# A change to a kernel

A Trainium2 kernel in Tile for eight cores. Each change is traced through the code before it is run; then its result is given, and at the end why.

## The inputs

From the reference program:

~~~python
D_MODEL = 2048
BATCH = 1
SEQ = 256
DEPTH = 1
CHUNK = 64
N_META = 16
D_MIX = D_MODEL
D_POOL = D_MIX // 2
POOL_WINDOWS = (2, 4, 8, 16)
N_POOL_GROUPS = len(POOL_WINDOWS)
POOL_GROUP = D_POOL // N_POOL_GROUPS
D_ATT = D_MIX - D_POOL
HEAD_DIM = 128
N_HEADS = D_ATT // HEAD_DIM
D_IN = D_POOL + 3 * D_ATT + N_HEADS
D_FF = ((8 * D_MODEL // 3 + 255) // 256) * 256
Q_BLOCK = 128
EPS = 1e-6
kernel_name = "hymba_pool_fox_macaron_block"
_drawn_inputs = setup_float32
def setup_float32(seed: int = 0) -> dict:
    key = jax.random.key(0)
    ks = jax.random.split(key, 20)
    f32 = jnp.float32
    def nrm(k, shape, s):
        return jax.random.normal(k, shape, f32) * s
    def gain(k, shape):
        return 1.0 + 0.05 * jax.random.normal(k, shape, f32)
    return {
        "x": jax.random.normal(ks[0], (BATCH, SEQ, D_MODEL), f32),
        "meta_tokens": nrm(ks[1], (N_META, D_MODEL), 1.0),
        "ffn1_norm": gain(ks[2], (DEPTH, D_MODEL)),
        "ffn1_w_gate": nrm(ks[3], (DEPTH, D_MODEL, D_FF), D_MODEL ** -0.5),
        "ffn1_w_up": nrm(ks[4], (DEPTH, D_MODEL, D_FF), D_MODEL ** -0.5),
        "ffn1_w_down": nrm(ks[5], (DEPTH, D_FF, D_MODEL), D_FF ** -0.5),
        "mix_norm": gain(ks[6], (DEPTH, D_MODEL)),
        "w_in": nrm(ks[7], (DEPTH, D_MODEL, D_IN), D_MODEL ** -0.5),
        "b_forget": jax.random.uniform(ks[8], (DEPTH, N_HEADS), f32, minval=1.0, maxval=5.0),
        "q_norm": gain(ks[9], (DEPTH, HEAD_DIM)),
        "k_norm": gain(ks[10], (DEPTH, HEAD_DIM)),
        "pool_w": nrm(ks[11], (DEPTH, N_POOL_GROUPS, POOL_GROUP, POOL_GROUP), POOL_GROUP ** -0.5),
        "pool_scale": 1.0 + 0.1 * jax.random.normal(ks[12], (DEPTH, D_POOL), f32),
        "w_out": nrm(ks[13], (DEPTH, D_MIX, D_MODEL), D_MIX ** -0.5),
        "ffn2_norm": gain(ks[14], (DEPTH, D_MODEL)),
        "ffn2_w_gate": nrm(ks[15], (DEPTH, D_MODEL, D_FF), D_MODEL ** -0.5),
        "ffn2_w_up": nrm(ks[16], (DEPTH, D_MODEL, D_FF), D_MODEL ** -0.5),
        "ffn2_w_down": nrm(ks[17], (DEPTH, D_FF, D_MODEL), D_FF ** -0.5),
    }
def setup_float32(seed=0):
    import zlib
    import numpy as np
    out = dict(_drawn_inputs(seed))
    spreads = {}
    factors = {'q_norm': 6.121, 'k_norm': 6.045, 'ffn2_norm': 3.357}
    for name, (base, spread) in spreads.items():
        noise = np.random.default_rng([zlib.crc32(name.encode()), seed]).standard_normal(out[name].shape)
        drawn = base * np.exp(spread * noise) if base else spread * noise
        out[name] = __import__('jax').numpy.asarray(drawn.astype(out[name].dtype))
    for name, factor in factors.items():
        out[name] = (out[name] * factor).astype(out[name].dtype)
    return out
def setup_inputs():
    return {k: jnp.asarray(v).astype(jnp.bfloat16) for k, v in setup_float32(0).items()}
~~~

## The kernel

This version passes the check below. Parts that the changes do not touch are left out, as marked.

~~~python
import ml_dtypes
import numpy as np
import concourse.bass as bass
import concourse.tile as tile
from concourse import masks, mybir
BF = mybir.dt.bfloat16
F32 = mybir.dt.float32
AF = mybir.ActivationFunctionType
OP = mybir.AluOpType
ET = mybir.EngineType
CORES = ("core_a", "core_b", "hbm")
GROUPS = [list(range(8))]
D = 2048
T = 272
NM = 16
S = 256
FF = 704
EPS = 1e-6
BIG = 1e30
KT = 16
HO = (0, 144)
HW = (144, 128)
LN_EXP = "natural_log_exp_and_others"
SILU = "silu_and_others"
def input_shard_spec():
    return {
        "ffn1_w_gate": (None, None, CORES),
        "ffn1_w_up": (None, None, CORES),
        "ffn1_w_down": (None, CORES, None),
        "ffn2_w_gate": (None, None, CORES),
        "ffn2_w_up": (None, None, CORES),
        "ffn2_w_down": (None, None, CORES),
        "w_out": (None, None, CORES),
    }
# ... lines 35 to 43 left out
    for core in range(8):
# ... lines 45 to 59 left out
def kernel(tc, ins, outs):
    nc = tc.nc
    with tc.manual_schedule(engines={ET.PE, ET.Activation, ET.DVE, ET.SP}):
        _body(tc, nc, ins, outs[0])
def _body(tc, nc, ins, out):
    pe, dve, act, pool, sp = nc.tensor, nc.vector, nc.scalar, nc.gpsimd, nc.sync
    pid = sp.partition_id()
# ... lines 67 to 70 left out
    SYNC = mybir.DependencyInfo(mybir.DependencyClass.Sync, mybir.DependencyReason.DATA)
    last = []
    def wload(o, i, after=None, depth=3, q=None):
        x = (q or sp).dma_start(out=o, in_=i)
        if depth and len(last) >= depth:
            tc.add_manual_dep(x.ins, last[-depth].ins.name, SYNC, reason="pace")
        if after is not None:
            tc.add_manual_dep(x.ins, after.ins.name, SYNC, reason="turn")
        last.append(x)
    def sload(o, i):
        sp.dma_start(out=o, in_=i)
# ... lines 82 to 86 left out
    ):
        xrow = sb.tile([128, 2, D], BF, name="xrow", tag="late")
        xmeta = sb.tile([16, D], BF, name="xmeta", tag="lateh")
        nrm = sb.tile([16, 128], BF, name="nrm")
        xv = ins["x"][0].rearrange("(b p) d -> p b d", p=128)
        def load_x(c, q=None):
            cs = slice(c * 512, c * 512 + 512)
            wload(xrow[:, :, cs], xv[:, :, cs], depth=0, q=q)
# ... lines 95 to 98 left out
        hidr = sb.tile([128, 40 * S], BF, name="hidr")
        warm = hidr[:, 0:512]
        dve.memset(warm, 0.0)
        ident = sb.tile([128, 128], BF, name="ident")
        masks.make_identity(nc, ident[:])
        ident = ident[:]
        ones = sb.tile([128, 128], BF, name="ones")
        dve.memset(ones[:], 1.0)
        onesf = sb.tile([128, 128], F32, name="onesf")
        dve.memset(onesf[:], 1.0)
        epst = sb.tile([128, 1], F32, name="epst")
        dve.memset(epst[:], EPS)
        eps2 = sb.tile([128, 1], F32, name="eps2")
        dve.memset(eps2[:], EPS * EPS)
        ssq = sb.tile([128, 11], F32, name="ssq")
        dve.memset(ssq[:], 0.0)
        wf = sb.tile([128, 2, 9], BF, name="wf")
        dve.memset(wf[:], 0.0)
        sq1 = sb.tile([128, 9], BF, name="sq1")
        dve.memset(sq1[:], 0.0)
        dve.memset(sq1[:, 8:9], 1.0)
        gu = {}
        def gu_tiles(n):
            gu[n] = [sb.tile([128, 4, 2 * FF], BF, name=f"{n}_gu{c}", tag=f"wgu{c}") for c in range(4)]
            g = ins[n + "_w_gate"][0].rearrange("(k p) f -> p k f", p=128)
            u = ins[n + "_w_up"][0].rearrange("(k p) f -> p k f", p=128)
            return g, u
        g1_, u1_ = gu_tiles("ffn1")
        def load_gu(n, gv, uv, c, grp, depth):
            t = gu[n][c]
            kd = slice(c * 4, c * 4 + 4)
            if grp == 0:
                wload(t[:, :, 320:FF], gv[:, kd, 320:FF], depth=depth)
                wload(t[:, :, FF + 320 :], uv[:, kd, 320:FF], depth=depth)
            else:
                wload(t[:, :, FF : FF + 320], uv[:, kd, 0:320], depth=depth)
                wload(t[:, :, 0:320], gv[:, kd, 0:320], depth=depth)
        load_x(1)
        for kk in (slice(0, 2), slice(2, 4)):
            wload(gu["ffn1"][0][:, kk, 320:FF], g1_[:, kk, 320:FF], depth=0)
            wload(gu["ffn1"][0][:, kk, FF + 320 :], u1_[:, kk, 320:FF], depth=0)
        load_x(2)
        load_x(3)
        load_gu("ffn1", g1_, u1_, 1, 0, 0)
        for c in range(2, 4):
            load_gu("ffn1", g1_, u1_, c, 0, 0)
        for c in range(2):
            load_gu("ffn1", g1_, u1_, c, 1, 0)
        xsl = sb.tile([128, 2, 256], BF, name="xsl")
        xslm = sb.tile([16, 256], BF, name="xslm")
        sload(xsl[:], ins["x"][0, :, bass.ds(pid * 256, 256)].rearrange("(b p) d -> p b d", p=128))
        sload(xslm[:], ins["meta_tokens"][:, bass.ds(pid * 256, 256)])
        sload(wf[:, :, 0:8], ins["w_in"][0, bass.ds(pid * 256, 256), 4096:4104].rearrange("(m p) f -> p m f", p=128))
        for c in range(2, 4):
            load_gu("ffn1", g1_, u1_, c, 1, 0)
        rows = sb.tile([16, 128], BF, name="rows")
# ... lines 155 to 160 left out
        wd1 = sb.tile([128, 5, D], BF, name="wd1", tag="wd1")
        wd1h = sb.tile([64, D], BF, name="wd1h", tag="wd1h")
        wd1v = ins["ffn1_w_down"][0]
        wload(wd1h[:], wd1v[640:704])
        for j in (3, 4, 0, 1, 2):
            wload(wd1[:, j], wd1v[j * 128 : j * 128 + 128])
        def dn_tiles(n, tag):
            return (
                sb.tile([128, 5, 8, 256], BF, name=tag, tag=tag),
                sb.tile([64, 8, 256], BF, name=tag + "h", tag=tag + "h"),
            )
        def load_dn(n, tiles):
            w = ins[n + "_w_down"][0].rearrange("(r f) c -> f r c", r=8)
            for j in range(5):
                wload(tiles[0][:, j], w[j * 128 : j * 128 + 128])
            wload(tiles[1][:], w[640:704])
        bfr = sb.tile([1, 1], BF, name="bfr")
        sload(bfr[:], ins["b_forget"][:, bass.ds(pid, 1)])
        selt = sb.tile([72, 384], F32, name="selt")
        sload(selt[:], d_sel[bass.ds(pid, 1), :, :].rearrange("o p t -> p (o t)"))
        maskt = sb.tile([128, 144 + T], BF, name="maskt")
        sload(maskt[:], d_mask[:, :])
        bandt = sb.tile([128, 4, 128], BF, name="bandt")
        sload(bandt[:], d_band[bass.ds(pid, 1), :, :, :].rearrange("o p b t -> p (o b) t"))
        def warmup(n):
            for _ in range(n):
                p = ps.tile([128, 512], F32, name="pwarm", tag="acc")
                pe.matmul(p[:], warm[:, 0:128], warm, start=True, stop=True)
        warmup(6)
        gT = sb.tile([128, 16], F32, name="gT")
        p0 = pt.tile([128, 16], BF, name="p0", tag="t")
        pe.transpose(p0[:], nrm[:], ident[0:16, 0:16])
        dve.tensor_copy(gT[:], p0[:])
        xT = sb.tile([128, KT, T], BF, name="xT", tag="xT")
        p0 = pt.tile([128, KT, 16], BF, name="pmeta", tag="t")
        for k in range(KT):
            pe.transpose(p0[:, k, :], xmeta[:, k * 128 : k * 128 + 128], ident[0:16, 0:16])
        dve.tensor_tensor(xT[:, :, 0:16], p0[:], gT[:].unsqueeze(2).to_broadcast([128, KT, 16]), op=OP.mult)
        def trans_chunk(c, fill=0):
            for k in range(c * 4, c * 4 + 4):
                trans(k, fill)
        def trans(k, fill=0):
            if True:
                ks = slice(k * 128, k * 128 + 128)
                p = pt.tile([128, S], BF, name="ptx", tag="t")
                pe.transpose(p[:, 0:128], xrow[:, 0, ks], ident)
                pe.transpose(p[:, 128:256], xrow[:, 1, ks], ident)
                warmup(fill)
                if k % 2 == 0:
                    dve.tensor_scalar(xT[:, k, 16:], p[:], gT[:, k : k + 1], None, op0=OP.mult)
                else:
                    act.activation(xT[:, k, 16:], p[:], AF.Copy, scale=gT[:, k : k + 1])
        def gcol(i):
            return 640 if i < 0 else i * 128
        def ucol(i):
            return 768 + i * 128
        colA = [gcol(3), gcol(4), ucol(2), ucol(3), ucol(4)]
        accA = []
        def mm_chunk(c, ks=range(4)):
            for k in (c * 4 + i for i in ks):
                for i, col in enumerate(colA):
                    pe.matmul(accA[i][:], gu["ffn1"][c][:, k - c * 4, col : col + 128], xT[:, k, :], start=k == 0, stop=k == KT - 1)
        junk = sb.tile([128, D], BF, name="junk", tag="wo")
        def xsq(b, q):
            cs = slice(q * 512, q * 512 + 512)
            i = 3 + b * 4 + q
            act.activation(junk[:, cs], xrow[:, b, cs], AF.Square, accum_out=ssq[:, i : i + 1])
        trans_chunk(0, 1)
        trans_chunk(1, 0)
        accA += [ps.tile([128, T], F32, name=f"accA{i}", tag="acc") for i in range(5)]
        junk2 = sb.tile([16, D], BF, name="junk2", tag="pw")
        for k in range(8):
            mm_chunk(k // 4, (k % 4,))
            trans(k + 8)
            if k % 2:
                xsq(0, k // 2)
                xsq(1, k // 2)
            if k == 1:
                dve.scalar_tensor_tensor(junk2[:], xmeta[:], 1.0, xmeta[:], op0=OP.mult, op1=OP.mult, accum_out=ssq[0:16, 0:1])
        dve.tensor_reduce(ssq[:, 1:3], ssq[:, 3:11].rearrange("p (b q) -> p b q", q=4), axis=mybir.AxisListType.X, op=OP.add)
        mm_chunk(2)
        act.activation(ssq[:, 0:3], ssq[:, 0:3], AF.Ln, scale=1.0 / D, bias=epst[:, 0:1])
        act.activation(ssq[:, 0:3], ssq[:, 0:3], AF.Exp, scale=-0.5)
        act.preload_act_table_set(SILU)
        mm_chunk(3, range(0, 1))
        rb1 = sb.tile([128, T], F32, name="rb1")
        prb = pt.tile([128, T], F32, name="prb", tag="t")
        for col, n_, idx in ((0, 16, 0), (16, 128, 1), (144, 128, 2)):
            dg = wk.tile([128, 128], F32, name="dg", tag=("z", "rr", "sc")[idx], bufs=1)
            dve.tensor_scalar(dg[0:n_, 0:n_], ident[0:n_, 0:n_], ssq[0:n_, idx : idx + 1], None, op0=OP.mult)
            pe.matmul(prb[:, col : col + n_], onesf[0:n_, :], dg[0:n_, 0:n_], start=True, stop=True)
        dve.tensor_copy(rb1[:], prb[:])
        mm_chunk(3, range(1, 4))
        lo, hi = slice(0, 64), slice(64, 128)
        def proj(n, col, rhs, W, ks=range(KT), p=None):
            if p is None:
                p = ps.tile([128, W], F32, name="pgu", tag="acc")
            for k in ks:
                pe.matmul(p[:], gu[n][k // 4][:, k % 4, col : col + 128], rhs(k), start=k == ks_first, stop=k == ks_last)
            return p
        ks_first, ks_last = 0, KT - 1
        def sw(cc, dst, src, sem):
            inc = cc.remote_dma_broadcast_einops(dst, src, remote_sem=sem, repeat="R p f -> S p R f")
            cc.wait_inc(sem, inc, acquire=[dst])
            return cc.last_trigger
        hid = hidr[:].rearrange("p (j r t) -> p j r t", j=5, r=8)
        def xchg(side, h, m):
            o = side * 4352 + (m * 1152 if h == 0 else 2304 + m * 1024)
            return hidr[:, o : o + 8 * HW[h]].rearrange("p (r t) -> p r t", r=8)
        hgA = sb.tile([128, 2, 8, 144], BF, name="hgA")
        hgB = sb.tile([128, 2, 8, 128], BF, name="hgB")
        hgh = (hgA, hgB)
        stA = sb.tile([72, 144], F32, name="stA")
        stB = sb.tile([72, 128], F32, name="stB")
        sth = (stA, stB)
        class Glu:
            def __init__(self, cc, rb, W, off, sems, nm):
                self.cc, self.rb, self.W, self.off, self.sems, self.nm = cc, rb, W, off, sems, nm
                self.g = {}
                self.u = {}
                self.trig = None
            def _u(self, i):
                if i not in self.u:
                    self.u[i] = wk.tile([128, self.W], BF, name=f"u{self.nm}", tag="u", bufs=7)
                return self.u[i]
            def gate(self, i, p):
                self.g[i] = wk.tile([128, self.W], BF, name=f"g{self.nm}", tag="g", bufs=4)
                dve.tensor_tensor(self.g[i][:], p[:], self.rb[:], op=OP.mult)
            def up(self, i, p):
                dve.tensor_tensor(self._u(i)[hi], p[lo], self.rb[lo], op=OP.mult)
                dve.tensor_tensor(self._u(i + 1)[lo], p[hi], self.rb[hi], op=OP.mult)
            def mixed(self, p):
                self.g[5] = wk.tile([128, self.W], BF, name=f"gh{self.nm}", tag="gh", bufs=2)
                dve.tensor_tensor(self.g[5][lo], p[lo], self.rb[lo], op=OP.mult)
                dve.tensor_tensor(self._u(0)[lo], p[hi], self.rb[hi], op=OP.mult)
            def make(self, i, o):
                n_ = 128 if i < 5 else 64
                s1 = wk.tile([128, self.W], BF, name="s1", tag="s1")
                act.activation(s1[0:n_], self.g[i][0:n_], AF.Silu)
                dve.tensor_tensor(o[0:n_], s1[0:n_], self.u[i][0:n_], op=OP.mult)
            def send(self, i):
                n_ = 128 if i < 5 else 64
                hm = wk.tile([128, self.W], BF, name="hm", tag="hm", bufs=3)
                self.make(i, hm)
                cs = slice(self.off, self.off + self.W)
                dst = hid[:, i, :, cs] if i < 5 else hidh[:, :, cs]
                self.trig = sw(self.cc, dst, hm[0:n_], self.sems[i])
        h0T = sb.tile([128, 2, T], BF, name="h0T")
        hgain = sb.tile([128, 2, T], F32, name="hgain")
        h1T = sb.tile([128, 2, T], F32, name="h1T")
        hgs = sb.tile([128, 2, T], BF, name="hgs")
        sqs = sb.tile([128, 2, T], BF, name="sqs")
        gc = sb.tile([128, 16], F32, name="gc")
        gqk = sb.tile([128, 1], F32, name="gqk")
        bcol = sb.tile([128, 1], F32, name="bcol")
        wi = sb.tile([128, 4, KT, 128], BF, name="wi", tag="late")
        wid = ins["w_in"][0].rearrange("(k p) f -> p k f", p=128)
        hm1 = sb.tile([128, 6, T], BF, name="hm1")
        with tc.collective(replica_groups=GROUPS, shared_outs=[hidr[:], hgA[:], hgB[:], stA[:], stB[:]], sems=12) as cc:
            sems = cc.sems
            x1 = lambda k: xT[:, k, :]
            G = Glu(cc, rb1, T, 0, None, "1")
# ... lines 323 to 328 left out
            G.make(4, hm1[:, 4, :])
            G.mixed(proj("ffn1", gcol(-1), x1, T))
            G.make(5, hm1[:, 5, :])
            G.up(0, proj("ffn1", ucol(0), x1, T))
            G.gate(0, proj("ffn1", gcol(0), x1, T))
            G.make(0, hm1[:, 0, :])
            for m in range(2):
                ms = slice(m * 128, m * 128 + 128)
                p = pt.tile([128, T], BF, name="ptx", tag="t")
# ... lines 338 to 347 left out
            pw = sb.tile([128, 4, 2, 256], BF, name="pw", tag="pw")
            wload(pw[:], ins["pool_w"][0].rearrange("g (m p) c -> p g m c", p=128))
            wo = sb.tile([128, KT, 256], BF, name="wo", tag="wo")
# ... lines 351 to 353 left out
            for c, col in enumerate((1024, 2048, 3072, 0)):
                for kk in range(2):
                    k8 = slice(kk * 8, kk * 8 + 8)
                    wload(wi[:, c, k8], wid[:, k8, bass.ds(pid * 128 + col, 128)])
            p = pt.tile([128, 16], BF, name="pgc", tag="t")
            pe.transpose(p[:], rows[:], ident[0:16, 0:16])
            dve.tensor_copy(gc[:], p[:])
            ghalf = sb.tile([128, 2], F32, name="ghalf")
# ... lines 362 to 365 left out
            p = pt.tile([128, 1], F32, name="pb", tag="t")
            pe.matmul(p[:], ones[0:1, :], bfr[0:1, 0:1], start=True, stop=True)
            dve.tensor_copy(bcol[:], p[:])
            def down1(h, m, mid=None):
                W = HW[h]
                cs = slice(HO[h], HO[h] + W)
                nb = 3 if h == 0 else 4
                banks = [ps.tile([128, nb, W], F32, name=f"pd{h}{m}", tag="acc") for _ in range(0, 8, nb)]
                snd = xchg(0, h, m)
                full = (3, 4, 0, 1, 2)
                def one(d, j):
                    o = banks[d // nb][:, d % nb, :]
                    col = slice(d * 256 + m * 128, d * 256 + m * 128 + 128)
                    final = d % nb == nb - 1 or d == 7
                    if j < 5:
                        pe.matmul(o, wd1[:, j, col], hm1[:, j, cs], start=False, stop=final and j == full[-1])
                    else:
                        pe.matmul(o, wd1h[:, col], hm1[0:64, 5, cs], start=d % nb == 0, stop=False)
                def evac(b):
                    lo_, hi_ = b * nb, min(8, b * nb + nb)
                    src = banks[b][:, 0 : hi_ - lo_, :]
                    if b == 1:
                        act.copy(snd[:, lo_:hi_], src)
                    else:
                        dve.tensor_copy(snd[:, lo_:hi_], src)
                for d in range(8):
                    one(d, 5)
                if (h, m) == (0, 0):
                    for part in (full[0:4], full[4:]):
                        for d in range(8):
                            for j in part:
                                one(d, j)
                    for b in range(len(banks)):
                        evac(b)
                else:
                    for b in range(len(banks)):
                        for d in range(b * nb, min(8, b * nb + nb)):
                            for j in full:
                                one(d, j)
                        evac(b)
                        if b == 0 and mid is not None:
                            mid()
                sem = sems[2 * h + m]
                dst = xchg(1, h, m)
                inc = cc.remote_dma_broadcast_einops(dst, snd, remote_sem=sem, rearrange="R p S w -> S p R w")
                cc.wait_inc(sem, inc, acquire=[dst])
            def sum1(h, m):
                p = pt.tile([128, HW[h]], F32, name="psum1", tag="t")
                rcv = xchg(1, h, m)
                for r in range(8):
                    pe.matmul(p[:], ident, rcv[:, r, :], start=r == 0, stop=r == 7)
                return fin1(h, m, p)
            def fin1(h, m, p):
                cs = slice(HO[h], HO[h] + HW[h])
                dve.scalar_tensor_tensor(hgs[:, m, cs], p[:], ghalf[:, m : m + 1], hgain[:, m, cs], op0=OP.mult, op1=OP.add)
                tg = sw(cc, hgh[h][:, m], hgs[:, m, cs], sems[6 + 3 * h + m])
                dve.scalar_tensor_tensor(h1T[:, m, cs], p[:], 0.5, h0T[:, m, cs], op0=OP.mult, op1=OP.add)
                act.activation(sqs[:, m, cs], h1T[:, m, cs], AF.Square)
                dve.tensor_scalar(hgain[:, m, cs], h1T[:, m, cs], gc[:, 2 + m : 3 + m], None, op0=OP.mult)
                return tg
            def stat1(h):
                cs = slice(HO[h], HO[h] + HW[h])
                p = pt.tile([9, HW[h]], F32, name="pst", tag="t")
                for m in range(2):
                    pe.matmul(p[:], wf[:, m, :], hgs[:, m, cs], start=m == 0, stop=False)
                for m in range(2):
                    pe.matmul(p[:], sq1[:], sqs[:, m, cs], start=False, stop=m == 1)
                sts = wk.tile([9, HW[h]], F32, name="sts", tag="sts")
                act.copy(sts[:], p[:])
                inc = cc.remote_dma_broadcast_einops(sth[h][:], sts[:], remote_sem=sems[8 + 3 * h], repeat="R p f -> S (R p) f")
                cc.wait_inc(sems[8 + 3 * h], inc, acquire=[sth[h][:]])
                return cc.last_trigger
            pwT = sb.tile([128, 4, 2, 256], BF, name="pwT")
            def fold1():
                for b in range(2):
                    p = pt.tile([128, 2, 2, 256], BF, name="ppw", tag="t")
                    for g in range(2):
                        for dd in range(2):
                            for m in range(2):
                                pe.transpose(p[:, g, dd, m * 128 : m * 128 + 128], pw[:, 2 * b + g, m, dd * 128 : dd * 128 + 128], ident)
                    dve.tensor_tensor(
                        pwT[:, 2 * b : 2 * b + 2].rearrange("p g d c -> p (g d) c"), p[:].rearrange("p g d c -> p (g d) c"),
                        gc[:, 8 + 4 * b : 12 + 4 * b].unsqueeze(2).to_broadcast([128, 4, 256]), op=OP.mult,
                    )
            def fold2(g):
                p = ps.tile([128, 2, 256], F32, name="pfold", tag="acc")
                for m in range(2):
                    for dd in range(2):
                        pe.matmul(p[:, m, :], pwT[:, g, dd, m * 128 : m * 128 + 128], wo[:, 2 * g + dd, :], start=dd == 0, stop=dd == 1)
                act.copy(wo[:, 2 * g : 2 * g + 2, :], p[:])
            down1(0, 0)
            down1(0, 1)
            sum1(0, 0)
            down1(1, 0)
            fold1()
            sum1(0, 1)
            down1(1, 1, lambda: stat1(0))
            g2_, u2_ = gu_tiles("ffn2")
            def load_gu2(grp, depth, after=None):
                for c in range(4):
                    t = gu["ffn2"][c]
                    for h in range(2):
                        k2 = slice(h * 2, h * 2 + 2)
                        kd = slice(c * 4 + h * 2, c * 4 + h * 2 + 2)
                        if grp == 0:
                            wload(t[:, k2, 320:FF], g2_[:, kd, 320:FF], after, depth)
                            after = None
                            wload(t[:, k2, FF + 320 :], u2_[:, kd, 320:FF], depth=depth)
                        else:
                            wload(t[:, k2, FF : FF + 320], u2_[:, kd, 0:320], after, depth)
                            after = None
                            wload(t[:, k2, 0:320], g2_[:, kd, 0:320], depth=depth)
            zz = {}
            rb2 = {}
            kn = sb.tile([128, T], F32, name="kn")
            cum = sb.tile([128, T], F32, name="cum")
            vp = sb.tile([128, 3, 2, 128], BF, name="vp")
            ex = sb.tile([128, 64, 128], BF, name="ex", tag="wd1")
            mixr = ex[:, 0:32].rearrange("p (h c r) f -> p h c r f", h=2, c=2)
            h2g = ex[:, 32:64].rearrange("p (h m r) f -> p h m r f", h=2, m=2)
            st2 = sb.tile([8, 2, 128], F32, name="st2")
            def win(h, m, cs):
                if not zz:
                    pass
                for c in cs:
                    if (h, c // 2) not in zz:
                        zz[h, c // 2] = ps.tile([128, 2, HW[h]], F32, name=f"pz{h}{c}", tag="acc")
                    p = zz[h, c // 2]
                    for r in range(8):
                        pe.matmul(
                            p[:, c % 2, :], wi[:, c, 2 * r + m, :], hgh[h][:, m, r, :],
                            start=m == 0 and c % 2 == 0 and r == 0, stop=m == 1 and c % 2 == 1 and r == 7,
                        )
            def stats(h):
                W = HW[h]
                p = pt.tile([128, 2, W], F32, name="psel", tag="t")
                pe.matmul(p[:, 0, :], selt[:, 0:128], sth[h][:], start=True, stop=True)
                pe.matmul(p[:, 1, :], selt[:, 128:256], sth[h][:], start=True, stop=True)
                rb = sb.tile([128, W], F32, name=f"rb2{h}")
                act.activation(rb[:], p[:, 0, :], AF.Ln, scale=1.0 / D, bias=epst[:, 0:1])
                act.activation(rb[:], rb[:], AF.Exp, scale=-0.5)
                rb2[h] = rb
                fl = wk.tile([128, W], F32, name="fl", tag="fl", bufs=1)
                dve.tensor_tensor(fl[:], p[:, 1, :], rb[:], op=OP.mult)
                return fl
            def forget(h, fl):
                W = HW[h]
                cs = slice(HO[h], HO[h] + W)
                fa = wk.tile([128, W], F32, name="fa", tag="fa", bufs=1)
                act.activation(fa[:], fl[:], AF.Abs, bias=bcol[:, 0:1])
                act.activation(fa[:], fa[:], AF.Exp, scale=-1.0)
                act.activation(fa[:], fa[:], AF.Ln, bias=1.0)
                mn = wk.tile([128, W], F32, name="mn", tag="mn", bufs=1)
                dve.tensor_scalar(mn[:], fl[:], bcol[:, 0:1], 0.0, op0=OP.add, op1=OP.min)
                return mn, fa
            def forget2(h, mn, fa):
                W = HW[h]
                cs = slice(HO[h], HO[h] + W)
                dve.tensor_tensor(mn[:], mn[:], fa[:], op=OP.subtract)
                init = 0.0 if h == 0 else cum[:, 143:144]
                dve.tensor_tensor_scan(cum[:, cs], onesf[:, 0:1].to_broadcast([128, W]), mn[:], init, op0=OP.mult, op1=OP.add)
                nk = 144 if h == 0 else T
                mk = maskt[:, 0:144] if h == 0 else maskt[:, 144:]
                bias = sb.tile([128, nk], F32, name=f"bias{h}")
                dve.tensor_tensor(bias[:], cum[:, 0:nk], mk, op=OP.add)
                return bias
            def norm1(h):
                zs = wk.tile([128, 2, HW[h]], BF, name="zs", tag="zs")
                act.activation(zs[:], zz[h, 0][:], AF.Square)
                return zs
            def norm2(h, zs):
                W = HW[h]
                p = pt.tile([128, 2, W], F32, name="pn", tag="t")
                pe.matmul(p[:], selt[:, 256:384], sth[h][:].unsqueeze(1).to_broadcast([72, 2, W]), start=True, stop=False)
                pe.matmul(p[:], ones[:], zs[:], start=False, stop=True)
                rr = wk.tile([128, 2, W], F32, name="rr", tag="rr", bufs=1)
# ... lines 542 to 545 left out
                qn = sb.tile([128, 128], F32, name=f"qn{h}")
# ... lines 547 to 549 left out
            def vp1(h):
                W = HW[h]
                t = wk.tile([128, 2, W], BF, name="vpT", tag="vpT")
                dve.tensor_tensor(t[:], zz[h, 1][:], rb2[h][:].unsqueeze(1).to_broadcast([128, 2, W]), op=OP.mult)
                return t
            def vp2(h, t):
                p = pt.tile([128, 4, 128], BF, name="pvt", tag="t")
                for c in range(2):
                    pe.transpose(p[:, c, :], t[:, c, 0:128], ident)
                    if h == 0:
                        pe.transpose(p[0:16, 2 + c, :], t[:, c, 128:144], ident)
                act.copy(vp[:, 2 * h], p[:, 0:2])
                if h == 0:
                    act.copy(vp[0:16, 1], p[0:16, 2:4])
            def pooled(h):
                p = pt.tile([128, 128], F32, name="ppool", tag="t")
                if h == 0:
                    pe.matmul(p[:], vp[:, 0, 1, :], bandt[:, 0], start=True, stop=False)
                    pe.matmul(p[:], vp[0:16, 1, 1, :], bandt[0:16, 1], start=False, stop=True)
                else:
                    pe.matmul(p[:], vp[0:16, 1, 1, :], bandt[0:16, 2], start=True, stop=False)
                    pe.matmul(p[:], vp[:, 2, 1, :], bandt[:, 3], start=False, stop=True)
                po = wk.tile([128, 128], BF, name="pooled", tag="pooled")
                act.copy(po[:], p[:])
                sw(cc2, mixr[:, h, 0], po[:], s2[h])
            def score(h, qn, bias):
                nk = 144 if h == 0 else T
                p = pt.tile([128, nk], F32, name="pscore", tag="t")
                pe.matmul(p[:], qn[:], kn[:, 0:nk], start=True, stop=True)
                sc = wk.tile([128, T], F32, name="sc", tag="sc", bufs=1)
                mx = wk.tile([128, 1], F32, name="mx", tag="mx")
                dve.tensor_tensor_reduce(sc[:, 0:nk], p[:], bias[:], 1.0, 3e38, op0=OP.add, op1=OP.min, accum_out=mx[:])
                pr = wk.tile([128, T], F32, name="pr", tag="pr", bufs=1)
                sm = wk.tile([128, 1], F32, name="sm", tag="sm")
                act.activation(pr[:, 0:nk], sc[:, 0:nk], AF.Exp, bias=mx[:, 0:1], scale=-1.0, accum_out=sm[:, 0:1])
                dve.reciprocal(sm[:], sm[:])
                pb_ = wk.tile([128, T], BF, name="prb", tag="prb")
                dve.tensor_scalar(pb_[:, 0:nk], pr[:, 0:nk], sm[:, 0:1], None, op0=OP.mult)
                return pb_
            def probT(h, pb_):
                p = pt.tile([128, 3, 128], BF, name="ppt", tag="t")
                t = wk.tile([128, 3, 128], BF, name="prT", tag="prT")
                pe.transpose(p[:, 0, :], pb_[:, 0:128], ident)
                if h == 1:
                    pe.transpose(p[:, 1, :], pb_[:, 144:272], ident)
                pe.transpose(p[0:16, 2, :], pb_[:, 128:144], ident)
                dve.tensor_copy(t[:, 0 : 1 + h], p[:, 0 : 1 + h])
                act.copy(t[0:16, 2], p[0:16, 2])
                return t
            def attend(h, t):
                p = pt.tile([128, 128], F32, name="po", tag="t")
                pe.matmul(p[:], vp[:, 0, 0, :], t[:, 0], start=True, stop=False)
                if h == 1:
                    pe.matmul(p[:], vp[:, 2, 0, :], t[:, 1], start=False, stop=False)
                pe.matmul(p[:], vp[0:16, 1, 0, :], t[0:16, 2], start=False, stop=True)
                at = wk.tile([128, 128], BF, name="att", tag="att")
                dve.tensor_copy(at[:], p[:])
                return sw(cc2, mixr[:, h, 1], at[:], s2[2 + h])
            win(0, 0, range(4))
            sum1(1, 0)
            tgB = sum1(1, 1)
# ... lines 611 to 614 left out
            stat1(1)
            load_gu2(0, 3, tgB)
        hidh = sb.tile([64, 8, S], BF, name="hidh", tag="wd1h")
        fin = sb.tile([128, 2, 8, 256], BF, name="fin", tag="xT")
        with tc.collective(replica_groups=GROUPS, shared_outs=[ex[:], st2[:], hidr[:], hidh[:], fin[:]], sems=24) as cc2:
            s2, s3, cc3 = cc2.sems[0:10], cc2.sems[10:24], cc2
            h2T = sb.tile([128, 2, S], F32, name="h2T")
            h2s = sb.tile([128, 2, S], BF, name="h2s")
            sq2 = sb.tile([128, 2, S], BF, name="sq2")
            ph = {}
            rb3 = {}
            def wout(h, m, part):
                if part == 0:
                    ph[h, m] = ps.tile([128, 128], F32, name=f"ph{h}{m}", tag="acc")
                p = ph[h, m]
                for k in range(8):
                    src = mixr[:, h, part, k, :]
                    pe.matmul(p[:], wo[:, part * 8 + k, m * 128 : m * 128 + 128], src, start=part == 0 and k == 0, stop=part == 1 and k == 7)
            def fin2(h, m):
                cs = slice(h * 128, h * 128 + 128)
                c1 = slice(NM + h * 128, NM + h * 128 + 128)
                dve.scalar_tensor_tensor(h2s[:, m, cs], ph[h, m][:], gc[:, 2 + m : 3 + m], hgain[:, m, c1], op0=OP.mult, op1=OP.add)
                sw(cc2, h2g[:, h, m], h2s[:, m, cs], s2[4 + 3 * h + m])
                dve.tensor_tensor(h2T[:, m, cs], ph[h, m][:], h1T[:, m, c1], op=OP.add)
                act.activation(sq2[:, m, cs], h2T[:, m, cs], AF.Square)
            def stat2(h):
                cs = slice(h * 128, h * 128 + 128)
                p = pt.tile([1, 128], F32, name="pst2", tag="t")
                for m in range(2):
                    pe.matmul(p[:], ones[:, 0:1], sq2[:, m, cs], start=m == 0, stop=m == 1)
                sts = wk.tile([1, 128], F32, name="sts2", tag="sts2")
                act.copy(sts[:], p[:])
                inc = cc2.remote_dma_broadcast_einops(st2[:, h], sts[:], remote_sem=s2[6 + 3 * h], repeat="R p f -> S (R p) f")
                cc2.wait_inc(s2[6 + 3 * h], inc, acquire=[st2[:, h]])
            def rstd3(h):
                rb = sb.tile([128, 128], F32, name=f"rb3{h}")
                p = pt.tile([128, 128], F32, name="prs2", tag="t")
                pe.matmul(p[:], onesf[0:8, :], st2[:, h], start=True, stop=True)
                act.activation(rb[:], p[:], AF.Ln, scale=1.0 / D, bias=epst[:, 0:1])
                act.activation(rb[:], rb[:], AF.Exp, scale=-0.5)
                rb3[h] = rb
# ... lines 656 to 659 left out
            def ffn2a(h, part):
                if h not in acc2:
                    b0 = ps.tile([128, 4, 128], F32, name="pgu", tag="acc")
                    b1 = ps.tile([128, 128], F32, name="pgu", tag="acc")
                    acc2[h] = [b0[:, i, :] for i in range(4)] + [b1[:]]
                for k in part:
                    for i, (kind, t) in enumerate(cols2):
                        col = gcol(t) if kind == "g" else ucol(t)
                        pe.matmul(
                            acc2[h][i], gu["ffn2"][k // 4][:, k % 4, col : col + 128], h2g[:, h, k % 2, k // 2, :],
                            start=k == order[0] and i in (0, 4), stop=k == order[-1] and i in (3, 4),
                        )
            GL = {}
            def ffn2b(h):
                GL[h] = G = Glu(cc3, rb3[h], 128, h * 128, s3[6 * h : 6 * h + 6], "2")
                for p, (kind, i) in zip(acc2[h], cols2):
                    (G.gate if kind == "g" else G.up)(i, p)
                    if kind == "u" and i > 2:
                        G.send(i)
# ... lines 679 to 723 left out
            identf = sb.tile([128, 128], F32, name="identf")
            dve.tensor_copy(identf[:], ident)
            h2n = sb.tile([128, 2, 256], F32, name="h2n")
            def resid(h):
                p = pt.tile([128, 256], F32, name="ph2", tag="t")
                for m in range(2):
                    pe.transpose(p[:, m * 128 : m * 128 + 128], h2T[:, m, h * 128 : h * 128 + 128], identf[:])
                act.copy(h2n[:, h, :], p[:])
# ... lines 732 to 737 left out
            for h in range(2):
                xs = lambda k: h2g[:, h, k % 2, k // 2, :]
                G = GL[h]
# ... lines 741 to 747 left out
                resid(h)
            def down2(h, js, p):
                bs = slice(h * 128, h * 128 + 128)
                for j in js:
                    for r in range(8):
                        if j < 5:
                            pe.matmul(p[:], hid[:, j, r, bs], wd2[0][:, j, r, :], start=j == 3 and r == 0, stop=j == 2 and r == 7)
                        else:
                            pe.matmul(p[:], hidh[:, r, bs], wd2[1][:, r, :], start=False, stop=False)
            for h in range(2):
                p = ps.tile([128, 256], F32, name="pd2", tag="acc")
                down2(h, (3, 4, 5, 0, 1, 2), p)
                fo = wk.tile([128, 256], BF, name="fo", tag="fo")
                dve.scalar_tensor_tensor(fo[:], p[:], 0.5, h2n[:, h, :], op0=OP.mult, op1=OP.add)
                sw(cc3, fin[:, h], fo[:], s3[12 + h])
                sp.dma_start(out=out[0, h * 128 : h * 128 + 128, :], in_=fin[:, h].rearrange("p r f -> p (r f)"))
~~~

## The check

Each version is built for the chip and then run in the instruction-level simulator with its race detector on. The run must end, and the outputs must be finite and agree with the reference within bounds. A version can fail by a data race, a semaphore race, a deadlock, NaN or inf, wrong values, a read of memory that it has not written, or a refusal by the build. The simulator fills memory that was never written with NaN and refuses most reads of bytes that still belong to an earlier tile. Tile gives a tile its slot at its first write; tiles of one tag take their slots in the order in which the code first writes them, while other ready work may be reordered; a deadlock over slots is found when the kernel is built.

## Change 1, to the kernel above

~~~diff
--- before.py
+++ after.py
@@ -110,7 +110,7 @@
         dve.memset(epst[:], EPS)
         eps2 = sb.tile([128, 1], F32, name="eps2")
         dve.memset(eps2[:], EPS * EPS)
-        ssq = sb.tile([128, 11], F32, name="ssq")
+        ssq = sb.tile([128, 15], F32, name="ssq")
         dve.memset(ssq[:], 0.0)
         wf = sb.tile([128, 2, 9], BF, name="wf")
         dve.memset(wf[:], 0.0)
@@ -124,33 +124,28 @@
             u = ins[n + "_w_up"][0].rearrange("(k p) f -> p k f", p=128)
             return g, u
         g1_, u1_ = gu_tiles("ffn1")
-        def load_gu(n, gv, uv, c, grp, depth):
-            t = gu[n][c]
+        load_x(1)
+        for c in range(4):
+            for kk in (slice(0, 2), slice(2, 4)):
+                kd = slice(c * 4 + kk.start, c * 4 + kk.stop)
+                wload(gu["ffn1"][c][:, kk, 320:FF], g1_[:, kd, 320:FF], depth=0)
+                wload(gu["ffn1"][c][:, kk, FF + 320 :], u1_[:, kd, 320:FF], depth=0)
+            if c < 2:
+                load_x(c + 2)
+        for c in range(4):
             kd = slice(c * 4, c * 4 + 4)
-            if grp == 0:
-                wload(t[:, :, 320:FF], gv[:, kd, 320:FF], depth=depth)
-                wload(t[:, :, FF + 320 :], uv[:, kd, 320:FF], depth=depth)
-            else:
-                wload(t[:, :, FF : FF + 320], uv[:, kd, 0:320], depth=depth)
-                wload(t[:, :, 0:320], gv[:, kd, 0:320], depth=depth)
-        load_x(1)
-        for kk in (slice(0, 2), slice(2, 4)):
-            wload(gu["ffn1"][0][:, kk, 320:FF], g1_[:, kk, 320:FF], depth=0)
-            wload(gu["ffn1"][0][:, kk, FF + 320 :], u1_[:, kk, 320:FF], depth=0)
-        load_x(2)
-        load_x(3)
-        load_gu("ffn1", g1_, u1_, 1, 0, 0)
-        for c in range(2, 4):
-            load_gu("ffn1", g1_, u1_, c, 0, 0)
+            wload(gu["ffn1"][c][:, :, FF : FF + 320], u1_[:, kd, 0:320], depth=0)
         for c in range(2):
-            load_gu("ffn1", g1_, u1_, c, 1, 0)
+            kd = slice(c * 4, c * 4 + 4)
+            wload(gu["ffn1"][c][:, :, 0:320], g1_[:, kd, 0:320], depth=0)
         xsl = sb.tile([128, 2, 256], BF, name="xsl")
         xslm = sb.tile([16, 256], BF, name="xslm")
         sload(xsl[:], ins["x"][0, :, bass.ds(pid * 256, 256)].rearrange("(b p) d -> p b d", p=128))
         sload(xslm[:], ins["meta_tokens"][:, bass.ds(pid * 256, 256)])
         sload(wf[:, :, 0:8], ins["w_in"][0, bass.ds(pid * 256, 256), 4096:4104].rearrange("(m p) f -> p m f", p=128))
         for c in range(2, 4):
-            load_gu("ffn1", g1_, u1_, c, 1, 0)
+            kd = slice(c * 4, c * 4 + 4)
+            wload(gu["ffn1"][c][:, :, 0:320], g1_[:, kd, 0:320], depth=0)
         rows = sb.tile([16, 128], BF, name="rows")
         dve.memset(rows[:], 0.0)
         sload(rows[0:2, :], ins["mix_norm"][0, bass.ds(pid * 256, 256)].rearrange("(m p) -> m p", p=128))
@@ -159,21 +154,23 @@
         sload(rows[5:6, :], ins["k_norm"][:, :])
         sload(rows[8:16, :], ins["pool_scale"][0].rearrange("(k p) -> k p", p=128))
         wd1 = sb.tile([128, 5, D], BF, name="wd1", tag="wd1")
-        wd1h = sb.tile([64, D], BF, name="wd1h", tag="wd1h")
+        wd1h = sb.tile([128, D // 2], BF, name="wd1h", tag="wd1h")
         wd1v = ins["ffn1_w_down"][0]
-        wload(wd1h[:], wd1v[640:704])
+        wload(wd1h[0:64], wd1v[640:704, 0 : D // 2])
+        wload(wd1h[64:128], wd1v[640:704, D // 2 :])
         for j in (3, 4, 0, 1, 2):
             wload(wd1[:, j], wd1v[j * 128 : j * 128 + 128])
         def dn_tiles(n, tag):
             return (
                 sb.tile([128, 5, 8, 256], BF, name=tag, tag=tag),
-                sb.tile([64, 8, 256], BF, name=tag + "h", tag=tag + "h"),
+                sb.tile([128, 4, 256], BF, name=tag + "h", tag=tag + "h"),
             )
         def load_dn(n, tiles):
             w = ins[n + "_w_down"][0].rearrange("(r f) c -> f r c", r=8)
             for j in range(5):
                 wload(tiles[0][:, j], w[j * 128 : j * 128 + 128])
-            wload(tiles[1][:], w[640:704])
+            wload(tiles[1][0:64], w[640:704, 0:4])
+            wload(tiles[1][64:128], w[640:704, 4:8])
         bfr = sb.tile([1, 1], BF, name="bfr")
         sload(bfr[:], ins["b_forget"][:, bass.ds(pid, 1)])
         selt = sb.tile([72, 384], F32, name="selt")
@@ -223,26 +220,31 @@
         junk = sb.tile([128, D], BF, name="junk", tag="wo")
         def xsq(b, q):
             cs = slice(q * 512, q * 512 + 512)
-            i = 3 + b * 4 + q
+            i = 7 + b * 4 + q
             act.activation(junk[:, cs], xrow[:, b, cs], AF.Square, accum_out=ssq[:, i : i + 1])
+        junk2 = sb.tile([16, D], BF, name="junk2", tag="pw")
+        def msq(q):
+            cs = slice(q * 512, q * 512 + 512)
+            dve.scalar_tensor_tensor(junk2[:, cs], xmeta[:, cs], 1.0, xmeta[:, cs], op0=OP.mult, op1=OP.mult, accum_out=ssq[0:16, 3 + q : 4 + q])
         trans_chunk(0, 1)
-        trans_chunk(1, 0)
         accA += [ps.tile([128, T], F32, name=f"accA{i}", tag="acc") for i in range(5)]
-        junk2 = sb.tile([16, D], BF, name="junk2", tag="pw")
-        for k in range(8):
+        for k in range(14):
             mm_chunk(k // 4, (k % 4,))
-            trans(k + 8)
-            if k % 2:
-                xsq(0, k // 2)
-                xsq(1, k // 2)
-            if k == 1:
-                dve.scalar_tensor_tensor(junk2[:], xmeta[:], 1.0, xmeta[:], op0=OP.mult, op1=OP.mult, accum_out=ssq[0:16, 0:1])
-        dve.tensor_reduce(ssq[:, 1:3], ssq[:, 3:11].rearrange("p (b q) -> p b q", q=4), axis=mybir.AxisListType.X, op=OP.add)
-        mm_chunk(2)
+            if k < 12:
+                trans(k + 4)
+            if k % 4 == 3:
+                q = k // 4
+                xsq(0, q)
+                xsq(1, q)
+                msq(q)
+                if q == 2:
+                    xsq(0, 3)
+                    xsq(1, 3)
+                    msq(3)
+        dve.tensor_reduce(ssq[:, 0:3], ssq[:, 3:15].rearrange("p (b q) -> p b q", q=4), axis=mybir.AxisListType.X, op=OP.add)
         act.activation(ssq[:, 0:3], ssq[:, 0:3], AF.Ln, scale=1.0 / D, bias=epst[:, 0:1])
         act.activation(ssq[:, 0:3], ssq[:, 0:3], AF.Exp, scale=-0.5)
         act.preload_act_table_set(SILU)
-        mm_chunk(3, range(0, 1))
         rb1 = sb.tile([128, T], F32, name="rb1")
         prb = pt.tile([128, T], F32, name="prb", tag="t")
         for col, n_, idx in ((0, 16, 0), (16, 128, 1), (144, 128, 2)):
@@ -250,7 +252,7 @@
             dve.tensor_scalar(dg[0:n_, 0:n_], ident[0:n_, 0:n_], ssq[0:n_, idx : idx + 1], None, op0=OP.mult)
             pe.matmul(prb[:, col : col + n_], onesf[0:n_, :], dg[0:n_, 0:n_], start=True, stop=True)
         dve.tensor_copy(rb1[:], prb[:])
-        mm_chunk(3, range(1, 4))
+        mm_chunk(3, range(2, 4))
         lo, hi = slice(0, 64), slice(64, 128)
         def proj(n, col, rhs, W, ks=range(KT), p=None):
             if p is None:
@@ -278,7 +280,7 @@
                 self.cc, self.rb, self.W, self.off, self.sems, self.nm = cc, rb, W, off, sems, nm
                 self.g = {}
                 self.u = {}
-                self.trig = None
+                self.inc = 0
             def _u(self, i):
                 if i not in self.u:
                     self.u[i] = wk.tile([128, self.W], BF, name=f"u{self.nm}", tag="u", bufs=7)
@@ -303,8 +305,12 @@
                 hm = wk.tile([128, self.W], BF, name="hm", tag="hm", bufs=3)
                 self.make(i, hm)
                 cs = slice(self.off, self.off + self.W)
-                dst = hid[:, i, :, cs] if i < 5 else hidh[:, :, cs]
-                self.trig = sw(self.cc, dst, hm[0:n_], self.sems[i])
+                dst = hid[:, i, :, cs] if i < 5 else hidh[0:64, :, cs]
+                self.inc += self.cc.remote_dma_broadcast_einops(dst, hm[0:n_], remote_sem=self.sems, repeat="R p f -> S p R f")
+            def arrive(self):
+                cs = slice(self.off, self.off + self.W)
+                self.cc.wait_inc(self.sems, self.inc, acquire=[hid[:, :, :, cs], hidh[0:64, :, cs]])
+                dve.tensor_copy(hidh[hi, 0:4, cs], hidh[lo, 4:8, cs])
         h0T = sb.tile([128, 2, T], BF, name="h0T")
         hgain = sb.tile([128, 2, T], F32, name="hgain")
         h1T = sb.tile([128, 2, T], F32, name="h1T")
@@ -329,6 +335,7 @@
             G.make(4, hm1[:, 4, :])
             G.mixed(proj("ffn1", gcol(-1), x1, T))
             G.make(5, hm1[:, 5, :])
+            dve.tensor_copy(hm1[hi, 5, :], hm1[lo, 5, :])
             G.up(0, proj("ffn1", ucol(0), x1, T))
             G.gate(0, proj("ffn1", gcol(0), x1, T))
             G.make(0, hm1[:, 0, :])
@@ -354,7 +361,7 @@
             for c, col in enumerate((1024, 2048, 3072, 0)):
                 for kk in range(2):
                     k8 = slice(kk * 8, kk * 8 + 8)
-                    wload(wi[:, c, k8], wid[:, k8, bass.ds(pid * 128 + col, 128)])
+                    wload(wi[:, c, k8], wid[:, k8, bass.ds(pid * 128 + col, 128)], depth=2)
             p = pt.tile([128, 16], BF, name="pgc", tag="t")
             pe.transpose(p[:], rows[:], ident[0:16, 0:16])
             dve.tensor_copy(gc[:], p[:])
@@ -380,7 +387,10 @@
                     if j < 5:
                         pe.matmul(o, wd1[:, j, col], hm1[:, j, cs], start=False, stop=final and j == full[-1])
                     else:
-                        pe.matmul(o, wd1h[:, col], hm1[0:64, 5, cs], start=d % nb == 0, stop=False)
+                        side = lo if d < 4 else hi
+                        c0 = (d % 4) * 256 + m * 128
+                        pe.matmul(o, wd1h[side, c0 : c0 + 128], hm1[side, 5, cs], start=firsts[d // nb], stop=False)
+                        firsts[d // nb] = False
                 def evac(b):
                     lo_, hi_ = b * nb, min(8, b * nb + nb)
                     src = banks[b][:, 0 : hi_ - lo_, :]
@@ -388,7 +398,8 @@
                         act.copy(snd[:, lo_:hi_], src)
                     else:
                         dve.tensor_copy(snd[:, lo_:hi_], src)
-                for d in range(8):
+                firsts = [True] * len(banks)
+                for d in (0, 4, 1, 5, 2, 6, 3, 7):
                     one(d, 5)
                 if (h, m) == (0, 0):
                     for part in (full[0:4], full[4:]):
@@ -409,11 +420,15 @@
                 dst = xchg(1, h, m)
                 inc = cc.remote_dma_broadcast_einops(dst, snd, remote_sem=sem, rearrange="R p S w -> S p R w")
                 cc.wait_inc(sem, inc, acquire=[dst])
-            def sum1(h, m):
-                p = pt.tile([128, HW[h]], F32, name="psum1", tag="t")
+            def sum1(h, m, on_pe):
                 rcv = xchg(1, h, m)
-                for r in range(8):
-                    pe.matmul(p[:], ident, rcv[:, r, :], start=r == 0, stop=r == 7)
+                if on_pe:
+                    p = pt.tile([128, HW[h]], F32, name="psum1", tag="t")
+                    for r in range(8):
+                        pe.matmul(p[:], ident, rcv[:, r, :], start=r == 0, stop=r == 7)
+                else:
+                    p = wk.tile([128, HW[h]], F32, name="dsum1", tag="dsum", bufs=1)
+                    dve.tensor_reduce(p[:], rcv.rearrange("p r t -> p t r"), axis=mybir.AxisListType.X, op=OP.add)
                 return fin1(h, m, p)
             def fin1(h, m, p):
                 cs = slice(HO[h], HO[h] + HW[h])
@@ -455,10 +470,10 @@
                 act.copy(wo[:, 2 * g : 2 * g + 2, :], p[:])
             down1(0, 0)
             down1(0, 1)
-            sum1(0, 0)
+            sum1(0, 0, False)
             down1(1, 0)
             fold1()
-            sum1(0, 1)
+            sum1(0, 1, False)
             down1(1, 1, lambda: stat1(0))
             g2_, u2_ = gu_tiles("ffn2")
             def load_gu2(grp, depth, after=None):
@@ -606,18 +621,18 @@
                 dve.tensor_copy(at[:], p[:])
                 return sw(cc2, mixr[:, h, 1], at[:], s2[2 + h])
             win(0, 0, range(4))
-            sum1(1, 0)
-            tgB = sum1(1, 1)
+            sum1(1, 0, False)
+            tgB = sum1(1, 1, True)
             win(0, 1, (0, 1))
             zsA = norm1(0)
             flA = stats(0)
             win(0, 1, (2, 3))
             stat1(1)
             load_gu2(0, 3, tgB)
-        hidh = sb.tile([64, 8, S], BF, name="hidh", tag="wd1h")
+        hidh = sb.tile([128, 8, S], BF, name="hidh", tag="wd1h")
         fin = sb.tile([128, 2, 8, 256], BF, name="fin", tag="xT")
-        with tc.collective(replica_groups=GROUPS, shared_outs=[ex[:], st2[:], hidr[:], hidh[:], fin[:]], sems=24) as cc2:
-            s2, s3, cc3 = cc2.sems[0:10], cc2.sems[10:24], cc2
+        with tc.collective(replica_groups=GROUPS, shared_outs=[ex[:], st2[:], hidr[:], hidh[0:64], fin[:]], sems=14) as cc2:
+            s2, s3, cc3 = cc2.sems[0:10], cc2.sems[10:14], cc2
             h2T = sb.tile([128, 2, S], F32, name="h2T")
             h2s = sb.tile([128, 2, S], BF, name="h2s")
             sq2 = sb.tile([128, 2, S], BF, name="sq2")
@@ -671,7 +686,7 @@
                         )
             GL = {}
             def ffn2b(h):
-                GL[h] = G = Glu(cc3, rb3[h], 128, h * 128, s3[6 * h : 6 * h + 6], "2")
+                GL[h] = G = Glu(cc3, rb3[h], 128, h * 128, s3[h], "2")
                 for p, (kind, i) in zip(acc2[h], cols2):
                     (G.gate if kind == "g" else G.up)(i, p)
                     if kind == "u" and i > 2:
@@ -745,19 +760,24 @@
                         G.up(i, proj("ffn2", ucol(i), xs, 128, order))
                     G.gate(i, proj("ffn2", gcol(i), xs, 128, order))
                     G.send(i)
+                    if h == 1 and i == 1:
+                        GL[0].arrive()
                 resid(h)
+            GL[1].arrive()
             def down2(h, js, p):
                 bs = slice(h * 128, h * 128 + 128)
                 for j in js:
                     for r in range(8):
+                        if j == 5 and r > 3:
+                            continue
                         if j < 5:
-                            pe.matmul(p[:], hid[:, j, r, bs], wd2[0][:, j, r, :], start=j == 3 and r == 0, stop=j == 2 and r == 7)
+                            pe.matmul(p[:], hid[:, j, r, bs], wd2[0][:, j, r, :], start=j == 3 and r == 0, stop=False)
                         else:
-                            pe.matmul(p[:], hidh[:, r, bs], wd2[1][:, r, :], start=False, stop=False)
+                            pe.matmul(p[:], hidh[:, r, bs], wd2[1][:, r, :], start=False, stop=r == 3)
             for h in range(2):
                 p = ps.tile([128, 256], F32, name="pd2", tag="acc")
-                down2(h, (3, 4, 5, 0, 1, 2), p)
+                down2(h, (3, 4, 0, 1, 2, 5), p)
                 fo = wk.tile([128, 256], BF, name="fo", tag="fo")
                 dve.scalar_tensor_tensor(fo[:], p[:], 0.5, h2n[:, h, :], op0=OP.mult, op1=OP.add)
-                sw(cc3, fin[:, h], fo[:], s3[12 + h])
+                sw(cc3, fin[:, h], fo[:], s3[2 + h])
                 sp.dma_start(out=out[0, h * 128 : h * 128 + 128, :], in_=fin[:, h].rearrange("p r f -> p (r f)"))
~~~

### Trace

**1. The hunks in order.**
- `ssq` grows to 15 columns, memset to 0.
- `load_gu` goes and the ffn1 gate/up loads are reordered. They touch the four `wgu` tiles.
- `wd1h` becomes `[128, 1024]`. The second tile of `dn_tiles` becomes `[128, 4, 256]`.
- The start loop has 14 trips, with `msq` per quarter and one reduce of 12 columns.
- `Glu.send` adds to `self.inc` on one semaphore. `arrive` waits and copies into `hidh[hi]`.
- `hm1[hi, 5]` is a copy of `hm1[lo, 5]`.
- `wi` loads get `depth=2`.
- `down1` uses two row halves and `firsts`.
- `sum1` gets a DVE form with a `dsum` tile.
- `hidh` becomes 128 partitions, `sems=14`, and the indices into `s3` change.
- `down2` takes j = 5 last, with four K=128 matmuls.

**2. Are all ffn1 weights still loaded?** The tile has 1408 columns. The first loop writes 320:704 and 1024:1408 for c = 0..3, in k pairs 0:2 and 2:4. For c = 3, `kd` is 12:14 and then 14:16. The next loop writes 704:1024 for all four. The last two loops write 0:320 for c = 0,1 and c = 2,3. Coverage is complete. `load_x(2)` and `load_x(3)` come at c = 0 and 1; the load of x chunk 0 is in lines left out. No printed line calls `load_gu` after its removal, and `load_gu2` is separate. Closed for the printed lines.

**3. Does the loop read an xT slice before it is written?** `trans_chunk(0, 1)` writes k = 0..3. Trip 0 multiplies k = 0 and transposes 4. Trip 7 multiplies 7 and transposes 11. Trip 11 multiplies 11 and transposes 15. Trips 12 and 13 multiply only. `mm_chunk(3, range(2, 4))` gives 14 and 15, with `stop` at 15. Sixteen terms, each once. The `accA` tiles are made after the only filled transposes, so no `warmup` asks for an `acc` slot while they are held.

**4. Sums of squares.** `xsq` writes 7+4b+q, so 7..14. `msq` writes rows 0:16 of columns 3..6. q = 0, 1, 2 come at k = 3, 7, 11, and q = 3 also at k = 11. The view `ssq[:, 3:15]` gives b = 0 meta, b = 1 and 2 the two x blocks, matching the later `idx` 0, 1, 2. Rows 16:128 of 3:7 are zero from the memset, so Ln sees EPS and stays finite. Output 0:3 and input 3:15 are disjoint.

**5. The split of the tail rows.** `wd1h[0:64]` holds weight columns 0:1024 and `wd1h[64:128]` holds 1024:2048. For d = 5, m = 1: side hi, c0 = 1·256+128 = 384, which is global column 1408 = 5·256+128. Correct. `hm1[hi, 5, :]` is written by the DVE copy after `G.make(5, ...)` writes the lower half. The move from partitions 0:64 to 64:128 has the same form as `up`, which reads `p[hi]` into `[lo]`. It has one input, so no two-input quadrant rule applies.

**6. Are the accumulate bits right in the new order?** With h = 0 and nb = 3, d runs 0, 4, 1, 5, 2, 6, 3, 7 over banks 0, 1, 0, 1, 0, 2, 1, 2. `firsts` gives start to d = 0, 4 and 6, the first issued in each bank. The Trainium skill's PSUM page states that `first_mm` clears the bits of the whole bank and that a later group in disjoint columns overwrites. With the old expression d = 3 would have cleared bank 1 after d = 4 and 5; `firsts[d // nb] = False` prevents that. With h = 1 and nb = 4, start goes to d = 0 and 4. The full matmuls all carry `start=False`.

**7. Can lo and hi row tiles meet in one bank?** Those two matmuls use disjoint rows, 0:64 and 64:128. The PSUM page warns that different row tiles must not write one bank at once, and Tile gives TensorE pairs only queue order. For h = 1 lo uses bank 0 and hi bank 1, so never. For h = 0, bank 1 takes d = 4, 5 from hi and d = 3 from lo. Between d = 5 and d = 3 stand d = 2 (lo, bank 0) and d = 6 (hi, bank 2). d = 6 uses the rows of d = 5, so its stream follows that of d = 5. The TensorE page has MATMULs start and complete in program order, so d = 3 starts no earlier than d = 6, when d = 5 has finished streaming. No adjacent pair shares a bank. The full K=128 matmuls that follow use rows of both halves and queue behind both. This holds by stream timing and not by a semaphore, so a stricter detector could object. A residual risk stays.

**8. The DVE sum.** `rcv.rearrange("p r t -> p t r")` reduces over r = 8 in SBUF into an F32 `dsum` tile, so no low-precision output. `bufs=1`: both readers of `p` in `fin1` are DVE instructions, ahead of the next reduce on the same engine, and Tile supplies the waits. For (0, 0) and (0, 1) the sends are issued before the DVE reaches the reduce. DVE can stall there, but it waits only on peers' sends whose evacuations precede that point. For (1, 0) likewise. No cycle. `dsum` adds 576 bytes; the `wd1h` slot stays at 4096 through `hidh`. A full space total cannot be formed.

**9. One semaphore for six sends.** Per half, sends 3 and 4 come in `ffn2b`; the remaining calls are partly left out, but the printed loop sends i after its gate. `self.inc` collects every increment and `arrive` waits once, for the total. A partial set cannot reach that total, so the rule against two transfers sharing a semaphore, which concerns intermediate waits, is not broken. The halves use `s3[0]` and `s3[1]`, fin uses `s3[2]` and `s3[3]`, and 10+4 = 14 matches `sems=14`. `hm` rotates over 3 slots; its reuse rests on Tile tracking the transfer's source, and `acquire` never named the source before either, so the removed waits did not visibly guard it. This is a second residual risk.

**10. Can `arrive` deadlock?** `GL[0].arrive()` is at h = 1, i = 1, after all h = 0 sends of every core in program order. The later h = 1 sends may be delayed by it but are not needed by it. `GL[1].arrive()` follows the whole loop.

**11. Who writes what `down2` reads?** Peers write `hidh[0:64, 0:8, cs]`, and the DVE copy fills `hidh[64:128, 0:4, cs]` from ranks 4:8. For r = 3 the matmul reads ranks 3 and 7 against `wd2[1][:, 3]`, which holds weight ranks 3 and 7. `hidh[64:128, 4:8]` is never read. The shared region `hidh[0:64]` excludes the copy's target, and Tile orders copy before matmul. The group starts at j = 3, r = 0 and stops at j = 5, r = 3. Old K was 8·64, new K is 4·128: equal.

**12. Left-out uses.** Whether a hidden line uses `self.trig` is unseen. `depth=2` on `wi` only makes each load depend on the load two before it instead of three, which cannot form a cycle.

**13. Weighing.** No certain fault was found. The riskiest access is d = 3 on the low rows writing bank 1 after d = 5 on the high rows. The order `(0, 4, 1, 5, 2, 6, 3, 7)` closes it, with d = 6 between them. The shared semaphore is closed by the single wait for `self.inc`. The forecast is a pass, with a PSUM bank conflict as the leading alternative.

Verdict before the run: it passes the check (chance of passing: 75 in 100).

### Result

The version failed with a data race.

~~~text
concourse.bass_interp.WorkerRaceCondition: Worker process crashed during simulation: 1 (exit code 1), 2 (exit code 1), 3 (exit code 1), 4 (exit code 1), 5 (exit code 1), 6 (exit code 1), 7 (exit code 1), 8 (exit code 1)
Worker 1 raised bass_rust.PsumBankConflict: PSUM bank conflict (core 0): PE WRITE(pd00_625) and the earlier PE WRITE(pd00_625) both use PSUM bank 2, partitions 0-31, and nothing orders them: the earlier instruction is PE instruction #497 and engine PE is only synchronized with PE instructions through #389. PSUM collision: two Tensor Engine matmuls from different row tiles (stationary operands at SBUF partitions 64 and 0, tiling mode 64x128) write the same PSUM bank quadrant (partitions 0-127 and 0-127) without ordering. The PE array runs different row tiles of one tiling mode concurrently; on  [cut]
Prior Instruction I-630 :  PE Matmult out=[dt.float32@pd00_625_set+288:[[432, 128], [1, 144]]] in=[dt.bfloat16@hm1_434_set+105808:[[1632, 64], [1, 144]], dt.bfloat16@wd1h_183_set+65792:[[1024, 64], [1, 128]]] start_tensor_calc=False stop_tensor_calc=False tile_size=(64, 128) tile_position=(64, 0) ldweights=False  layer=timed_kernel
Current Instruction I-633 :  PE Matmult out=[dt.float32@pd00_625_set:[[432, 128], [1, 144]]] in=[dt.bfloat16@hm1_434_set+1360:[[1632, 64], [1, 144]], dt.bfloat16@wd1h_183_set+768:[[1024, 64], [1, 128]]] start_tensor_calc=False stop_tensor_calc=False tile_size=(64, 128) tile_position=(0, 0) ldweights=False  layer=timed_kernel
Prior Instruction Traceback:
File "kernel.py", line 63, in kernel
_body(tc, nc, ins, outs[0])
File "kernel.py", line 471, in _body
down1(0, 0)
File "kernel.py", line 403, in down1
one(d, 5)
File "kernel.py", line 392, in one
pe.ma
~~~

## Trying a fix

Step 7 names this pair: I-630 at offset 288, stationary partition 64, is d = 5; I-633 at offset 0, partition 0, is d = 3, same tile `pd00`. With `nb = 3`, change 1's halves meet there. Each bank needs one half; four 144-column blocks exceed 512, so two per bank.

~~~diff
--- before.py
+++ after.py
@@ -377,5 +377,5 @@
                 W = HW[h]
                 cs = slice(HO[h], HO[h] + W)
-                nb = 3 if h == 0 else 4
+                nb = 2 if h == 0 else 4
                 banks = [ps.tile([128, nb, W], F32, name=f"pd{h}{m}", tag="acc") for _ in range(0, 8, nb)]
                 snd = xchg(0, h, m)
~~~

For h = 0, banks 0 and 1 now take only d = 0..3 from the low rows, and banks 2 and 3 only d = 4..7 from the high rows; h = 1 was already split so. `firsts`, `final` and `evac` follow `nb`. Four `acc` slots are needed instead of three, and `accA` already holds five. The main risk is a second fault behind this one, such as the shared semaphore or the reuse of `hm`. Chance of passing: 76 in 100.

The patched version passed the check.

The run confirms the pass in the simulator, not on a chip. The patch cures the fault: within one call, the half-row tail matmuls of a bank now come from one row tile, and every row split of change 1 stays. Each h = 0 call takes one more `acc` slot. Within one `down1` call, no other printed pair of 64-row tiles shares a bank: with h = 1, `nb = 4` parts them at d = 4. Change 1's other hunks ran only together.

## Why change 1 failed

The deciding rule is on the Trainium skill's PSUM page: different row tiles may not write one bank at once, and software must synchronize them. Tile gives two TensorE writes only queue order. Before the change, every tail matmul in `down1` used rows 0:64, so no second 64-row tile existed.

A real overlap would harm a chip. Whether d = 6 in between always prevents it is not run and not settled by the page.

The trace in hindsight. Step 7 went wrong. It found the exact pair, d = 5 then d = 3 in bank 1, and stated that Tile gives TensorE only queue order. It then closed the pair with "d = 3 starts no earlier than d = 6, when d = 5 has finished streaming", and added that "a stricter detector could object". That put a timing argument in place of the synchronization the PSUM page demands. The end of streaming is not the end of the PSUM writes either: the TensorE page has a drain after the last column. Searching the printed code for a wait between `one(5, 5)` and `one(3, 5)` gives none, and the check includes a race detector. "No adjacent pair shares a bank" was true and beside the point.

Step 13 repeated this as a closure. Step 9's residual doubt about `hm` reuse was no fault for this check: the patched version keeps those lines. The counts in steps 4, 6 and 8 recount correctly.

To carry over. When K<128 matmuls use different row tiles, list for every PSUM bank and 32-partition quadrant which row tiles write it. Give each row tile of one tiling mode its own bank, or put a real synchronization between two that share a bank quadrant; matmuls to other banks placed between them are not one.
